# A change to a kernel

A Trainium2 kernel in raw Bass. Each change is traced through the code before it is run; then its result is given, and at the end why.

## The inputs

From the reference program:

~~~python
D_MODEL = 1024
BATCH = 1
SEQ = 1024
DEPTH = 1
GRID_W = 64
CTX_LEN = 256
EPS = 1e-6
MLA_HEADS = 8
MLA_Q_RANK = 256
MLA_KV_RANK = 128
MLA_NOPE = 64
MLA_ROPE = 32
MLA_V = 64
MLA_SCALE = (MLA_NOPE + MLA_ROPE) ** -0.5
ROPE_BASE = 10000.0
Q_BLOCK = 128
DN_HEADS = 4
DN_DK = 128
DN_DV = 128
DN_QKV = 2 * DN_HEADS * DN_DK + DN_HEADS * DN_DV
CONV_W = 5
CHUNK = 64
N_GROUPS = 4
EXPERTS_PER_GROUP = 8
N_EXPERTS = N_GROUPS * EXPERTS_PER_GROUP
TOP_K = 2
EXPERT_FF = 512
MOE_BLOCK = 128
MIX_WIDTH = MLA_HEADS * MLA_V + DN_HEADS * DN_DV
IN_SPLITS = (MLA_Q_RANK, MLA_KV_RANK, MLA_ROPE, DN_QKV, DN_HEADS * DN_DV, 2 * DN_HEADS, 2 * DN_HEADS)
IN_WIDTH = 2480
kernel_name = "hybrid_mla_gdn_hmoe_diffusion_block"
_drawn_inputs = setup_inputs
def setup_inputs(seed: int = 0) -> dict:
    key = jax.random.key(seed)
    ks = iter(jax.random.split(key, 40))
    nrm = lambda shape, scale: jax.random.normal(next(ks), shape, jnp.float32) * scale
    gain = lambda shape: 1.0 + nrm(shape, 0.02)
    L = DEPTH
    dt = jnp.exp(jax.random.uniform(next(ks), (L, 2, DN_HEADS), jnp.float32,
                                    minval=math.log(1e-3), maxval=math.log(1e-1)))
    a_init = jax.random.uniform(next(ks), (L, 2, DN_HEADS), jnp.float32, minval=1.0, maxval=16.0)
    return {
        "x": nrm((BATCH, SEQ, D_MODEL), 1.0),
        "c": nrm((BATCH, D_MODEL), 1.0),
        "ctx": nrm((BATCH, CTX_LEN, D_MODEL), 1.0),
        "c_ctx": nrm((D_MODEL,), 1.0),
        "w_ada": nrm((L, D_MODEL, 6 * D_MODEL), 0.5 * D_MODEL ** -0.5),
        "b_ada": nrm((L, 6 * D_MODEL), 0.02),
        "norm_mix_pre": gain((L, D_MODEL)),
        "norm_mix_post": gain((L, D_MODEL)),
        "norm_ffn_pre": gain((L, D_MODEL)),
        "norm_ffn_post": gain((L, D_MODEL)),
        "w_in": nrm((L, D_MODEL, IN_WIDTH), D_MODEL ** -0.5),
        "mla_q_norm": gain((L, MLA_Q_RANK)),
        "w_q_up": nrm((L, MLA_Q_RANK, MLA_HEADS * (MLA_NOPE + MLA_ROPE)), MLA_Q_RANK ** -0.5),
        "mla_kv_norm": gain((L, MLA_KV_RANK)),
        "w_kv_up": nrm((L, MLA_KV_RANK, MLA_HEADS * (MLA_NOPE + MLA_V)), MLA_KV_RANK ** -0.5),
        "dn_conv": nrm((L, CONV_W, DN_QKV), CONV_W ** -0.5),
        "dn_A_log": jnp.log(a_init),
        "dn_dt_bias": dt + jnp.log(-jnp.expm1(-dt)),
        "dn_norm": gain((L, DN_DV)),
        "w_out": nrm((L, MIX_WIDTH, D_MODEL), MIX_WIDTH ** -0.5),
        "w_router_group": nrm((L, D_MODEL, N_GROUPS), D_MODEL ** -0.5),
        "b_router_group": nrm((L, N_GROUPS), 0.01),
        "w_router_expert": nrm((L, N_GROUPS, D_MODEL, EXPERTS_PER_GROUP), D_MODEL ** -0.5),
        "b_router_expert": nrm((L, N_GROUPS, EXPERTS_PER_GROUP), 0.01),
        "w_exp_gate": nrm((L, N_EXPERTS, D_MODEL, EXPERT_FF), D_MODEL ** -0.5),
        "w_exp_up": nrm((L, N_EXPERTS, D_MODEL, EXPERT_FF), D_MODEL ** -0.5),
        "w_exp_down": nrm((L, N_EXPERTS, EXPERT_FF, D_MODEL), EXPERT_FF ** -0.5),
    }
def setup_inputs(seed=0):
    import zlib
    import numpy as np
    out = dict(_drawn_inputs(seed))
    spreads = {}
    factors = {'norm_ffn_post': 8.0,
     'mla_q_norm': 5.366,
     'mla_kv_norm': 4.263,
     'b_router_group': 2.687,
     'b_router_expert': 3.29}
    for name, (base, spread) in spreads.items():
        noise = np.random.default_rng([zlib.crc32(name.encode()), seed]).standard_normal(out[name].shape)
        drawn = base * np.exp(spread * noise) if base else spread * noise
        out[name] = __import__('jax').numpy.asarray(drawn.astype(out[name].dtype))
    for name, factor in factors.items():
        out[name] = (out[name] * factor).astype(out[name].dtype)
    return out
~~~

## The kernel

This version passes the check below. Parts that the changes do not touch are left out, as marked.

~~~python
from contextlib import ExitStack
import numpy as np
import concourse.bass as bass
from concourse import mybir
ALU = mybir.AluOpType
ACT = mybir.ActivationFunctionType
AX_X = mybir.AxisListType.X
F32 = mybir.dt.float32
BF16 = mybir.dt.bfloat16
I32 = mybir.dt.int32
U32 = mybir.dt.uint32
P = 128
D = 1024
KT = D // P
SEQ = 1024
CTX = 256
TOK = SEQ + CTX
TT = TOK // P
LT = SEQ // P
EPS = 1e-6
CHUNKS = [(0, 512), (512, 512), (1024, 256)]
H = 8
NOPE, ROPE, VD = 64, 32, 64
QR, KVR = 256, 128
SCALE = (NOPE + ROPE) ** -0.5
WA = QR + KVR + 16
DH = 4
DK = 128
# ... lines 29 to 42 left out
def shape_constants():
    i = np.arange(P)
    c = {}
    ident = np.eye(P)
    tri_f = (i[:, None] <= i[None, :]).astype(float)
    tri_b = (i[:, None] >= i[None, :]).astype(float)
# ... lines 49 to 64 left out
    half = ROPE // 2
# ... lines 66 to 69 left out
    rope = np.zeros((P, SEQ))
# ... lines 71 to 74 left out
class Banks:
    def __init__(self, full, free):
        self.full_sem, self.free_sem = full, free
        self.uses = [0] * 8
        self.freed = [0] * 8
        self.jobs, self.parts = {}, {}
    def plan(self, key, bank, parts=1):
        self.jobs[key] = (bank, self.uses[bank] + 1, self.freed[bank])
        self.parts[key] = parts
        self.uses[bank] += 1
        self.freed[bank] += parts
    def bank(self, key):
        return self.jobs[key][0]
    def acquire(self, pe, key):
        bank, _, before = self.jobs[key]
        if before:
            pe.wait_ge(self.free_sem[bank], before)
        return bank
    def filled(self, ins, key):
        ins.then_inc(self.full_sem[self.jobs[key][0]], 1)
    def await_full(self, eng, key):
        bank, use, _ = self.jobs[key]
        eng.wait_ge(self.full_sem[bank], use)
        return bank
    def release(self, ins, key):
        ins.then_inc(self.free_sem[self.jobs[key][0]], 1)
    def await_read(self, eng, key):
        bank, _, before = self.jobs[key]
        eng.wait_ge(self.free_sem[bank], before + self.parts[key])
class Chain:
    def __init__(self, eng, sem):
        self.eng, self.sem, self.count = eng, sem, 0
# ... lines 107 to 112 left out
        self.tensor, self.size, self.top = tensor, size, 0
    def take(self, *dims):
        n = int(np.prod(dims))
        v = self.tensor[:, self.top:self.top + n]
        self.top += n
        assert self.top <= self.size, self.top
        if len(dims) == 2:
            v = v.rearrange("p (a b) -> p a b", b=dims[1])
        elif len(dims) == 3:
            v = v.rearrange("p (a b c) -> p a b c", b=dims[1], c=dims[2])
        return v
# ... lines 124 to 127 left out
def hybrid_block_kernel(nc, io, stop=99):
    with ExitStack() as ctx:
        sem = lambda name: ctx.enter_context(nc.semaphore(name))
        size = 53200
        arena = Arena(ctx.enter_context(nc.sbuf_tensor("arena", [P, size], F32)), size)
        ps = ctx.enter_context(nc.psum_tensor("ps", [P, 8, 512], F32))
        banks = Banks([sem(f"bank_full{b}") for b in range(8)], [sem(f"bank_read{b}") for b in range(8)])
        dram = lambda name, *shape: nc.dram_tensor(name, shape, F32, kind="Internal").ap()
        take = arena.take
        ident, ones, tri_f, tri_b = (take(P) for _ in range(4))
        base = arena.tensor[:, 0:4 * P]
# ... lines 139 to 142 left out
        c_col = take(2, KT)
        sc_col = take(KT, 2)
        modc = take(6, 2, KT)
        mix_scale = take(2, KT)
        ffn_scale = take(KT)
        eps_col = take(1)
        neg_a, dt_col = take(8), take(8)
        ssx, sdx, rx = take(TT), take(TT), take(TT)
        ss_a, sd_a, r_a = take(TT, 2), take(TT, 2), take(TT, 2)
        ba = take(TT, 16)
        rope = take(SEQ)
        zero = take(P)
        gate = [take(2 * TT * DH) for _ in range(9)]
        g_all, beta, gc, ngc, egc, bege, egl, kdc, gtmp = gate
        persistent_top = arena.top
        z = take(LT, DH * DK)
        qT = take(DH, SEQ)
        kT = take(DH, TOK)
        vT = take(DH, TOK)
# ... lines 162 to 182 stand in the diff
        raw_end = arena.top
        arena.top = max(ada_top + 8 * D, raw_end)
        an = take(2, QR + KVR)
        rope_tmp = an.rearrange("p a b -> p (a b)")
        junk = take(D // 2).bitcast(BF16)
        in_proj_top = arena.top
        gt_rows = rope_tmp[:, 0:2 * P]
        arena.top = mixer_top
# ... lines 191 to 204 left out
        arena.top = z_at
# ... lines 206 to 208 left out
        arena.top = v_at
# ... lines 210 to 213 left out
        arena.top = mixer_top
# ... lines 215 to 228 left out
        def weights(n, at, row, rows=1):
            return arena.tensor[:, bass.ds(slot_of(n) + (at + row * 512), rows * 512)]
        arena.top = v_at + WB
# ... lines 232 to 251 left out
        arena.top = tmp_at
# ... lines 253 to 255 left out
        mark, before = take(LT * E), take(LT * E)
# ... lines 257 to 266 left out
        arena.top = oacc_at
        wo0 = take(KT, 512)
        arena.top = oacc_at
        xg, yo = take(D), take(D)
        arena.top = wo1_at
        xT = take(KT, P)
        hh, hid, hidT = take(FF), take(FF), take(FT, P)
        f_out = take(D)
        def f_at(t, k):
            n = TOPK * t + k
            return wbuf[1][:, n * D:(n + 1) * D] if n < 12 else wbuf[0][:, (n - 12) * D:(n - 11) * D]
# ... lines 278 to 287 stand in the diff
            sem("raw_edge"), sem("conv_done"), sem("silu_done"), sem("sq_done"), sem("norm_done"))
        eps_set = sem("eps_set")
        gate_a, gate_b, gate_c, gate_d, gate_e, gate_f, gate_g = (sem(f"gate_{x}") for x in "abcdefg")
        rows_out, masks_in, dn_start, s_zero = sem("rows_out"), sem("masks_in"), sem("dn_start"), sem("s_zero")
        two = lambda name: [sem(name + x) for x in ("_fwd", "_bwd")]
        rows_in, gm_ready, et_ready, lt_done, u0_ready, nlm_ready, r_ready, o_used = (
            two(x) for x in ("rows_in", "gm_ready", "et_ready", "lt_done", "u0_ready", "nlm_ready", "r_ready", "o_used"))
        att_in, att_set, dn_sq, dn_ss, dn_sd, dn_rn, dn_out = (
            sem(x) for x in ("att_in", "att_set", "dn_sq", "dn_ss", "dn_sd", "dn_rn", "dn_out"))
        q_rot, qb_ready, rden_step = sem("q_rot"), sem("qb_ready"), sem("rden_step")
        wo_in, xr_in, y_sd, y_ss, x2_ss, x2_sd, xn_out, xn2_ready, rt_in, gate1_set, diag_set = (
            sem(x) for x in ("wo_in", "xr_in", "y_sd", "y_ss", "x2_ss", "x2_sd", "xn_out", "xn2_ready", "rt_in", "gate1_set", "diag_set"))
        x2_ready, r_exp, r_expd, r_exp2, r_exp2d, marks_set, ext_set, base_set, flag_set, hot_set, route_set = (
            sem(x) for x in ("x2_ready", "r_exp", "r_expd", "r_exp2", "r_exp2d", "marks_set", "ext_set", "base_set", "flag_set",
                             "hot_set", "route_set"))
        gate_in, up_in, down_in, tok_in, y_out = (sem(x) for x in ("gate_in", "up_in", "down_in", "tok_in", "y_out"))
        xt_full, xt_done, g_full, u_full, hs_done, h_done, ht_full, ht_done, d_full, y_done, idx_set = (
            sem(x) for x in ("xt_full", "xt_done", "g_full", "u_full", "hs_done", "h_done", "ht_full", "ht_done", "d_full", "y_done", "idx_set"))
        zero_out = sem("zero_out")
        f_in = [sem(f"f_in{i}") for i in range(4)]
        pool_tick, sp_tick, f_y0, f_sum, f_ss, f_sd, f_done, all_in = (
            sem(x) for x in ("pool_tick", "sp_tick", "f_y0", "f_sum", "f_ss", "f_sd", "f_done", "all_in"))
        xn_dram, yb_dram = dram("xn_dram", SEQ, D), dram("yb_dram", COLS * P, D)
        gate_rows = dram("gate_rows", 2 * TT * DH, 2 * P)
# ... lines 312 to 317 left out
        def gate_cols(d, c):
            at = (d * TT + c) * DH
            return slice(at, at + DH)
        dn_order = []
        for i in range(TT + 1):
# ... lines 323 to 332 left out
            for level in range(6):
# ... lines 334 to 338 left out
                    both("gQ", i + 1)
                if level == 3:
                    both("gK", i + 1)
                    for lv in range(6):
# ... lines 343 to 367 stand in the diff
                    plan(("qkv", n, i), i + 3 * (n % 2))
            if 1 <= n <= 8:
                for i in range(len(chans(n - 1))):
                    plan(("ss", n - 1, i), 6 + i % 2)
# ... lines 372 to 439 left out
        for u in range(LT + 3):
# ... lines 441 to 443 left out
            if 0 <= u - 2 < LT:
                for half in range(2):
                    plan(("x2T", u - 2, half), 4 + half)
            if 0 <= u - 3 < LT:
                plan(("rt", u - 3), 6 + u % 2)
        for key, b in (("rank", 0), ("count", 1), ("base", 2), ("eid", 3), ("idx", 4)):
            plan((key,), b)
        moe_idle = list(banks.freed)
# ... lines 452 to 464 stand in the diff
            sp.dma_start(conv_w, io["conv_cols"].rearrange("p (n w) -> p n w", w=CONV)).then_inc(small_in, 16)
# ... lines 466 to 504 stand in the diff
            sp.wait_ge(eps_set, 1)
            sp.dma_start(yb_dram[E * P:COLS * P, :].rearrange("(p r) (g c) -> p (r g) c", p=P, c=P),
                         mid(zero, (COLS - E) * KT)).then_inc(zero_out, 16)
            for i in range(TT):
                for d in range(2):
# ... lines 510 to 512 left out
                    sp.dma_start(rows[:, d].rearrange("p h c -> p (h c)"),
                                 gate_rows[r0:r0 + DH, :].rearrange("h c -> (h c)").partition_broadcast(P)).then_inc(rows_in[d], 16)
            banks.await_full(sp, ("tv", TT - 1, 1))
            banks.await_full(sp, ("tv", TT - 1, 0))
            sp.dma_start(w_q, io["w_q_up4"].rearrange("(k p) n -> p k n", p=P)).then_inc(att_in, 16)
            sp.dma_start(w_k, io["w_k_up"]).then_inc(att_in, 16)
            sp.dma_start(w_v, io["w_v_up"]).then_inc(att_in, 16)
# ... lines 520 to 523 left out
            sp.dma_start(wo1, w_out[:, :, 512:D]).then_inc(wo_in, 16)
            sp.dma_start(w_rt, io["w_router"].rearrange("(p j) n -> p j n", j=KT)).then_inc(rt_in, 16)
            sp.dma_start(b_rt, io["b_router"].partition_broadcast(P)).then_inc(rt_in, 16)
            sp.dma_start(route, io["k_route"]).then_inc(rt_in, 16)
# ... lines 528 to 532 left out
            def load_expert(e, n, first):
                for w, at, k, read, landed in ((io["w_exp_gate"], 0, KT, g_full, gate_in), (io["w_exp_up"], UP_AT, KT, u_full, up_in),
                                               (io["w_exp_down"], DOWN_AT, FT, d_full, down_in)):
                    src = w[0][bass.ds(e, 1)].rearrange("a (p j) f -> (a p) (j f)", j=k)
# ... lines 537 to 542 left out
                    sp.dma_start(dst, src).then_inc(landed, 16)
# ... lines 544 to 560 left out
            out = io["out"].rearrange("a t d -> (a t) d")
            for t in range(LT):
                sp.wait_ge(f_done, t + 1)
                sp.dma_start(out[t * P:(t + 1) * P, :], x2[:, t]).then_inc(all_in, 16)
# ... lines 565 to 612 stand in the diff
                    banks.filled(ins, ("A", t))
                if t >= 1:
                    s = t - 1
                    pe.wait_ge(an_ready, s + 1)
                    b = banks.acquire(pe, ("AT", s))
# ... lines 618 to 642 stand in the diff
                    for i, (c0, cn) in enumerate(chans(n)):
                        b = banks.acquire(pe, ("qkv", n, i))
                        for k in range(KT):
                            ins = pe.matmul(ps[:, b, 0:cn], w_c[:, n % 3, k, :], hT[:, k, c0:c0 + cn], start=(k == 0), stop=(k == KT - 1))
                        banks.filled(ins, ("qkv", n, i))
# ... lines 648 to 880 left out
                hidden(n, False)
                down(n)
                turn_hidden(n)
            down(blocks)
# ... lines 885 to 926 stand in the diff
                    if n >= 2:
                        act.wait_ge(conv_done, n - 1)
                    for i, (c0, cn) in enumerate(chans(n)):
                        b = banks.await_full(act, ("qkv", n, i))
                        o = HALO + c0 + (2 * HALO if i == 2 else 0)
# ... lines 932 to 939 left out
                if n < 12:
                    act.wait_ge(conv_done, n + 1)
                    if n < 8:
                        width = SEQ if n < DH else CW
                        act.activation(acc[:, n % 2, 0:width], acc[:, n % 2, 0:width], ACT.Silu).then_inc(silu_done, 1)
                    else:
                        act.activation(vT[:, n - 8, 0:SEQ], acc[:, n % 2, 0:SEQ], ACT.Silu)
                        act.activation(vT[:, n - 8, SEQ:TOK], acc[:, n % 2, SEQ + 2 * HALO:CW], ACT.Silu).then_inc(silu_done, 1)
            for stage, i, d, level in dn_order:
                if stage == "gQ":
                    act.wait_ge(gm_ready[d], i + 1)
                    at = gate_cols(d, chunk_of(i, d)).start
# ... lines 952 to 955 left out
                elif stage == "tr":
                    b = banks.await_full(act, ("tk", i, d))
                    at = gate_cols(d, chunk_of(i, d)).start
# ... lines 959 to 967 left out
            for item in att:
# ... lines 969 to 991 left out
                elif kind == "dt":
                    b = banks.await_full(act, item + (0,))
                    banks.release(act.activation(mixT[:, 4:8, h * P:(h + 1) * P], ps[:, b, :].rearrange("p (a b) -> p a b", b=P), ACT.Copy,
                                                 scale=dn_gain[:, 0:1]), item + (0,))
# ... lines 996 to 1003 left out
            for u in range(LT + 3):
# ... lines 1005 to 1016 left out
                if 0 <= u - 2 < LT:
                    t = u - 2
                    b = banks.await_full(act, ("x2T", t, 0))
                    for j in range(4):
                        ins = act.activation(h2T[:, t % 2, j, :], ps[:, b, j * P:(j + 1) * P], ACT.Identity,
                                             bias=modc[:, 3, 0, j:j + 1], scale=ffn_scale[:, j:j + 1])
# ... lines 1023 to 1027 left out
            def modulate_half():
                for j in range(4):
                    ins = act.activation(xT[:, j, :], ps[:, 0, j * P:(j + 1) * P], ACT.Identity,
                                         bias=modc[:, 3, 0, j:j + 1], scale=ffn_scale[:, j:j + 1])
# ... lines 1032 to 1055 left out
            act.sem_inc(y_done, 3)
            act.sem_inc(y_out, 16)
# ... lines 1058 to 1069 left out
            for t in range(LT):
                act.wait_ge(f_in[t % 4], 16 * TOPK * (t // 4 + 1))
                act.activation(f_at(t, 0), f_at(t, 0), ACT.Copy, scale=cw[:, 0, t:t + 1]).then_inc(f_y0, 1)
                if t >= 1:
                    square_sum(t - 1)
            square_sum(LT - 1)
        @block.gpsimd
        def _(pool):
# ... lines 1078 to 1083 stand in the diff
            for n in range(8):
                width = SEQ if n < DH else CW
                pool.wait_ge(silu_done, n + 1)
                if n >= 1:
# ... lines 1088 to 1167 left out
            with pool.Fori(1, blocks + 1) as n:
                pool.wait_ge(xt_full, n)
                pool.sem_inc(pool_tick, 1)
                gather(bass.ds(n, 1), n + (made + 1))
            pool.wait_ge(y_out, 16 * blocks + 16)
            pool.sem_inc(pool_tick, 1)
# ... lines 1174 to 1180 left out
        def _(dve):
            step = Chain(dve, dve_step)
            def x_norm(t):
                dve.wait_ge(x_sd, t + 1)
                step(dve.reciprocal(rx[:, t:t + 1], sdx[:, t:t + 1]))
                dve.tensor_scalar(x_ring[:, t % 3, :], x_ring[:, t % 3, :], rx[:, t:t + 1], None, ALU.mult).then_inc(xn_ready, 1)
            def mod_out(m):
                b = banks.await_full(dve, ("mod", m))
# ... lines 1189 to 1236 stand in the diff
            over_t = lambda ap: ap.rearrange("p (s h) -> p s h", s=2).unsqueeze(2).to_broadcast([P, 2, TT, DH])
            dve.tensor_tensor(flat4(g_all), by_dir(ba[:, :, 8:16]), over_t(dt_col), ALU.add).then_inc(gate_a, 1)
            dve.wait_ge(gate_a, 1)
            dve.scalar_tensor_tensor(gtmp, g_all, -1.0, g_all, ALU.mult, ALU.min).then_inc(gate_c, 1)
# ... lines 1241 to 1243 left out
            step(dve.tensor_scalar(ba[:, :, 0:8], ba[:, :, 0:8], 1.0, None, ALU.add))
            step(dve.reciprocal(ba[:, :, 0:8], ba[:, :, 0:8]))
            step(dve.tensor_copy(flat4(beta), by_dir(ba[:, :, 0:8])))
            dve.wait_ge(gate_d, 1)
# ... lines 1248 to 1253 stand in the diff
            dve.tensor_scalar(ngc, ps[:, b, 0:n80], -1.0, None, ALU.mult)
            step(dve.tensor_copy(egl, ps[:, b, P:P + n80]))
            banks.release(dve.tensor_tensor(kdc, ps[:, b, P:P + n80], gc, ALU.subtract), ("gc",))
            banks.await_read(dve, ("gc",))
            dve.sem_inc(gate_f, 1)
            b = banks.await_full(dve, ("gT",))
            banks.release(dve.tensor_copy(gt_rows[0:n80, :], ps[0:n80, b, 0:2 * P]), ("gT",))
# ... lines 1261 to 1339 left out
                        banks.release(dve.tensor_tensor(o1[:, d], o1[:, d], ps[:, b, :], ALU.add), ("I", i, d))
# ... lines 1341 to 1457 left out
            banks.release(dve.tensor_copy(end_col[0:E, :], ps[0:E, b, 64:65]), ("base",))
# ... lines 1459 to 1531 left out
def lay_out(inputs):
# ... lines 1533 to 1535 left out
    q, kv, kr, qkv, zz, b, g = np.split(w_in, np.cumsum([256, 128, 32, 1536, 512, 8, 8])[:-1].tolist(), axis=1)
# ... lines 1537 to 1549 left out
def kernel(**inputs):
# ... lines 1551 to 1555 left out
    io, feed = {}, {}
    for name, a in arrays.items():
        feed[f"in_{name}"] = a
        io[name] = nc.dram_tensor(f"in_{name}", a.shape, mybir.dt.from_np(a.dtype), kind="ExternalInput").ap()
    io["out"] = nc.dram_tensor("out", (1, SEQ, D), F32, kind="ExternalOutput").ap()
# ... lines 1561 to 1563 left out
~~~

## The check

Each version is built for the chip and then run in the instruction-level simulator with its race detector on. The run must end, and the outputs must be finite and agree with the reference within bounds. A version can fail by a data race, a semaphore race, a deadlock, NaN or inf, wrong values, a read of memory that it has not written, or a refusal by the build. The simulator fills memory that was never written with NaN and refuses most reads of bytes that still belong to an earlier tile.

## Change 1, to the kernel above

~~~diff
--- before.py
+++ after.py
@@ -162,21 +162,27 @@
         qnT = take(2, SEQ)
         kvnT = take(TOK)
         krT = take(TOK)
+        w_ada_of = lambda at: arena.tensor[:, at:at + KT * D].rearrange("p (a b) -> p a b", b=D)
+        w_ada_1, w_ada_2 = w_ada_of(persistent_top), w_ada_of(persistent_top + KT * D)
+        mod_rows_at = persistent_top + 2 * KT * D
+        mod_rows = arena.tensor[:, mod_rows_at:mod_rows_at + 2 * D].rearrange("p (a b) -> p a b", b=D)
+        assert mod_rows_at + 2 * D <= persistent_top + LT * DH * DK + DH * (SEQ + 2 * TOK)
         mixer_top = arena.top
         hT = take(KT, TOK)
         w_a = take(KT, WA)
-        w_r = take(KT, P)
-        after_wr = arena.top
+        after_wa = arena.top
         arena.top = mixer_top + KT * TOK
         w_z = take(KT, DH * DK)
-        arena.top = max(arena.top, after_wr)
+        arena.top = max(arena.top, after_wa)
         ring_top = arena.top
         x_ring = take(3, D)
         arena.top = ring_top
         w_c = take(3, KT, P)
+        w_r = w_c[:, 2]
         ada_top = arena.top
-        w_ada = take(2, 4, D)
+        w_ada_0 = take(KT, D)
         arena.top = ada_top
+        w_ada = [w_ada_0, w_ada_1, w_ada_2]
         raw = take(2, RAW)
         acc = take(2, CW)
         sq, rn = take(CW), take(CW)
@@ -278,10 +284,11 @@
         dve_step, act_step, pool_step = sem("dve_step"), sem("act_step"), sem("pool_step")
         consts_in, small_in = sem("consts_in"), sem("small_in")
         x_in = [sem(f"x_in{i}") for i in range(3)]
-        ada_in = [sem(f"ada_in{i}") for i in range(2)]
+        ada_in = [sem(f"ada_in{i}") for i in range(8)]
+        c_in, ada_summed = sem("c_in"), [sem(f"ada_summed{m}") for m in range(2, 6)]
         wr_in, wa_in, wz_in = sem("wr_in"), sem("wa_in"), sem("wz_in")
         wc_in = [sem(f"wc_in{i}") for i in range(3)]
-        silu_c, ada_used = sem("silu_c"), sem("ada_used")
+        silu_c = sem("silu_c")
         x_sd, xn_ready, mix_mod = sem("x_sd"), sem("xn_ready"), sem("mix_mod")
         a_sd, an_ready = sem("a_sd"), sem("an_ready")
         raw_edge, conv_done, silu_done, sq_done, norm_done = (
@@ -343,25 +350,37 @@
                         both("nlm", i + 1, lv)
                 if level < 5:
                     both("T", i, level)
+        M2_AT = 4
         plan = banks.plan
-        plan(("mod", 0), 6)
-        plan(("mod", 1), 7)
-        for t in range(TT):
+        def plan_x(t):
             for half in range(2):
                 plan(("xT", t, half), 2 * (t % 2) + half)
-        for n in range(3):
-            plan(("kr", n), 4 + n % 2)
+        for m in range(2):
+            for half in range(2):
+                plan(("row", m, half), 4 + 2 * m + half)
+        plan_x(0)
+        plan_x(1)
+        for m in range(2):
+            plan(("mod", m), 4 + m)
         for t in range(TT + 1):
+            if t + 2 < TT:
+                plan_x(t + 2)
             if t < TT:
                 plan(("A", t), 6 + t % 2)
             if t >= 1:
                 plan(("AT", t - 1), 4 + (t - 1) % 2)
-        for m in range(2, 6):
-            plan(("mod", m), m % 4)
-        plan(("gc",), 4)
-        plan(("gT",), 5)
+            if t == M2_AT:
+                plan(("mod", 2), 4)
+        for n in range(3):
+            plan(("kr", n), n)
+        for m in range(3, 6):
+            plan(("mod", m), (m + 1) % 4 + 4 * (m == 3))
         for t in range(LT):
             plan(("z", t), 4 + t % 4)
+            if t == 3:
+                plan(("gc",), 0)
+            if t == 5:
+                plan(("gT",), 1)
         for n in range(13):
             if n < 12:
                 for i in range(len(chans(n))):
@@ -452,13 +471,25 @@
         block = ctx.enter_context(nc.Block())
         @block.sync
         def _(sp):
-            sp.dma_start(base, io["k_base"]).then_inc(consts_in, 16)
             for i, name in enumerate(("c", "c_ctx")):
                 src = io[name] if name == "c_ctx" else io[name].rearrange("a d -> (a d)")
-                sp.dma_start(c_col[:, i, :], src.rearrange("(p j) -> p j", j=KT)).then_inc(small_in, 16)
+                sp.dma_start(c_col[:, i, :], src.rearrange("(p j) -> p j", j=KT)).then_inc(c_in, 16)
+            def load_x(t):
+                src = io["x"].rearrange("a t d -> (a t) d") if t < LT else io["ctx"].rearrange("a t d -> (a t) d")
+                at = t if t < LT else t - LT
+                if t >= 3:
+                    banks.await_full(sp, ("xT", t - 3, 1))
+                sp.dma_start(x_ring[:, t % 3, :], src[at * P:(at + 1) * P, :]).then_inc(x_in[t % 3], 16)
+            ada = io["w_ada"].rearrange("a (p j) n -> (a p) j n", j=KT)
+            for q in range(4):
+                m, half = q // 2, q % 2
+                sp.dma_start(w_ada[m][:, 4 * half:4 * half + 4, :], ada[:, 4 * half:4 * half + 4, m * D:(m + 1) * D]).then_inc(ada_in[q], 16)
+            sp.dma_start(base, io["k_base"]).then_inc(consts_in, 16)
+            load_x(0)
             sp.dma_start(b_ada, io["b_ada"].rearrange("a (m p j) -> (a p) m j", p=P, j=KT)).then_inc(small_in, 16)
             for i, name in enumerate(("norm_mix_pre", "norm_mix_post", "norm_ffn_pre", "norm_ffn_post")):
                 sp.dma_start(gains[:, i, :], io[name].rearrange("a (p j) -> (a p) j", j=KT)).then_inc(small_in, 16)
+            load_x(1)
             sp.dma_start(q_gain, io["q_gain_cols"]).then_inc(small_in, 16)
             sp.dma_start(kv_gain, io["mla_kv_norm"].rearrange("a (p j) -> (a p) j", j=1)).then_inc(small_in, 16)
             sp.dma_start(dn_gain, io["dn_norm"].rearrange("a (p j) -> (a p) j", j=1)).then_inc(small_in, 16)
@@ -466,39 +497,35 @@
             sp.dma_start(neg_a, io["dn_A_log"].rearrange("a s h -> (a s h)").partition_broadcast(P)).then_inc(small_in, 16)
             sp.dma_start(dt_col, io["dn_dt_bias"].rearrange("a s h -> (a s h)").partition_broadcast(P)).then_inc(small_in, 16)
             sp.dma_start(rope, io["k_rope"]).then_inc(small_in, 16)
-            def load_x(t):
-                src = io["x"].rearrange("a t d -> (a t) d") if t < LT else io["ctx"].rearrange("a t d -> (a t) d")
-                at = t if t < LT else t - LT
-                if t >= 3:
-                    banks.await_full(sp, ("xT", t - 3, 1))
-                sp.dma_start(x_ring[:, t % 3, :], src[at * P:(at + 1) * P, :]).then_inc(x_in[t % 3], 16)
-            ada = io["w_ada"].rearrange("a (p j) n -> (a p) j n", j=KT)
-            def load_ada(q):
-                m, half = q // 2, q % 2
-                if q >= 2:
-                    sp.wait_ge(ada_used, q - 1)
-                sp.dma_start(w_ada[:, q % 2], ada[:, 4 * half:4 * half + 4, m * D:(m + 1) * D]).then_inc(ada_in[q % 2], 16)
-            load_x(0)
-            load_x(1)
             load_x(2)
-            for q in range(4):
-                load_ada(q)
-            sp.dma_start(w_r, io["w_in_r"].rearrange("(p j) n -> p j n", j=KT)).then_inc(wr_in, 16)
             sp.dma_start(w_a, io["w_in_a"].rearrange("(p j) n -> p j n", j=KT)).then_inc(wa_in, 16)
+            sp.dma_start(w_ada[2], ada[:, :, 2 * D:3 * D]).then_inc(ada_in[4], 16)
+            def load_ada(m):
+                sp.dma_start(w_ada[m % 3], ada[:, :, m * D:(m + 1) * D]).then_inc(ada_in[m + 2], 16)
             for t in range(3, TT):
                 load_x(t)
-            for q in range(4, 12):
-                load_ada(q)
+                if t in (5, 7):
+                    m = (t - 5) // 2
+                    banks.await_full(sp, ("row", m, 1))
+                    load_ada(m + 3)
+                if t - 3 == M2_AT + 1:
+                    banks.await_full(sp, ("mod", 2))
+                    load_ada(5)
+            banks.await_full(sp, ("xT", TT - 2, 1))
+            sp.dma_start(w_r, io["w_in_r"].rearrange("(p j) n -> p j n", j=KT)).then_inc(wr_in, 16)
             banks.await_full(sp, ("A", TT - 1))
             sp.dma_start(w_z, io["w_in_z"].rearrange("(p j) n -> p j n", j=KT)).then_inc(wz_in, 16)
-            banks.await_read(sp, ("gT",))
-            sp.dma_start(gate_rows, gt_rows[0:2 * TT * DH, :]).then_inc(rows_out, 16)
             banks.await_full(sp, ("xT", TT - 1, 1))
             for n in range(12):
+                if n == 2:
+                    banks.await_full(sp, ("kr", 2))
                 if n >= 3:
                     banks.await_full(sp, ("qkv", n - 3, len(chans(n - 3)) - 1))
                 sp.dma_start(w_c[:, n % 3], io["w_in_qkv"].rearrange("(p j) n -> p j n", j=KT)[:, :, n * P:(n + 1) * P])\
                   .then_inc(wc_in[n % 3], 16)
+                if n == 2:
+                    banks.await_read(sp, ("gT",))
+                    sp.dma_start(gate_rows, gt_rows[0:2 * TT * DH, :]).then_inc(rows_out, 16)
             sp.dma_start(masks, io["k_masks"].rearrange("p (a b) -> p a b", b=P)).then_inc(masks_in, 16)
             banks.await_full(sp, ("qkv", 11, 2))
             sp.wait_ge(rows_out, 16)
@@ -565,48 +592,55 @@
             sp.wait_ge(all_in, 16 * LT)
         @block.tensor
         def _(pe):
-            def mods(m):
+            def mod_rows_of(m):
+                for half in range(2):
+                    banks.acquire(pe, ("row", m, half))
+                for k in range(KT):
+                    if k % 4 == 0:
+                        pe.wait_ge(ada_in[2 * m + k // 4], 16)
+                    for half in range(2):
+                        ins = pe.matmul(ps[0:2, 4 + 2 * m + half, :], sc_col[:, k, :], w_ada[m][:, k, half * 512:(half + 1) * 512],
+                                        start=(k == 0), stop=(k == KT - 1))
+                        if k == KT - 1:
+                            banks.filled(ins, ("row", m, half))
+            def mod_cols(m):
+                for half in range(2):
+                    banks.await_read(pe, ("row", m, half))
                 b = banks.acquire(pe, ("mod", m))
-                for half in range(2):
-                    q = 2 * m + half
-                    pe.wait_ge(ada_in[q % 2], 16 * (q // 2 + 1))
-                    for k in range(4):
-                        for j in range(KT):
-                            ins = pe.matmul(ps[:, b, 2 * j:2 * j + 2], w_ada[:, q % 2, k, j::KT], sc_col[:, 4 * half + k, :],
-                                            start=(half == 0 and k == 0 and j == 0), stop=(half == 1 and k == 3),
-                                            skip_group_check=True)
-                    if half == 0:
-                        ins.then_inc(ada_used, 1)
+                for j in range(KT):
+                    ins = pe.matmul(ps[:, b, 2 * j:2 * j + 2], mod_rows[0:2, m, j::KT], ident[0:2, 0:2],
+                                    start=(j == 0), stop=True, skip_group_check=True)
                 banks.filled(ins, ("mod", m))
-            def ada_slot_free(m):
-                pe.wait_ge(banks.full_sem[banks.bank(("mod", m))], banks.jobs[("mod", m)][1])
-                pe.sem_inc(ada_used, 1)
-            pe.wait_ge(silu_c, 1)
-            pe.wait_ge(consts_in, 16)
-            for m in range(2):
-                mods(m)
-                ada_slot_free(m)
-            for t in range(TT):
+            def mod_sum(m):
+                pe.wait_ge(ada_summed[m - 2], 1)
+                b = banks.acquire(pe, ("mod", m))
+                for j in range(KT):
+                    ins = pe.matmul(ps[:, b, 2 * j:2 * j + 2], w_ada[m % 3][:, 0, j::KT], ones[:, 0:2],
+                                    start=(j == 0), stop=True, skip_group_check=True)
+                banks.filled(ins, ("mod", m))
+            def turn_x(t):
                 pe.wait_ge(xn_ready, t + 1)
                 for half in range(2):
                     b = banks.acquire(pe, ("xT", t, half))
                     for j in range(4):
                         ins = pe.transpose(ps[:, b, j * P:(j + 1) * P], x_ring[:, t % 3, 4 * half + j::KT], ident)
                     banks.filled(ins, ("xT", t, half))
-            def await_h(t):
-                banks.await_read(pe, ("xT", t, 0))
-                banks.await_read(pe, ("xT", t, 1))
-            pe.wait_ge(wr_in, 16)
-            for n, (c0, cn) in enumerate(CHUNKS):
-                for t in range(c0 // P, (c0 + cn) // P):
-                    await_h(t)
-                b = banks.acquire(pe, ("kr", n))
-                for k in range(KT):
-                    ins = pe.matmul(ps[:, b, 0:cn], w_r[:, k, :], hT[:, k, c0:c0 + cn], start=(k == 0), stop=(k == KT - 1))
-                banks.filled(ins, ("kr", n))
-            pe.wait_ge(wa_in, 16)
+            pe.wait_ge(silu_c, 1)
+            for m in range(2):
+                mod_rows_of(m)
+            pe.wait_ge(consts_in, 16)
+            turn_x(0)
+            turn_x(1)
+            for m in range(2):
+                mod_cols(m)
             for t in range(TT + 1):
+                if t + 2 < TT:
+                    turn_x(t + 2)
                 if t < TT:
+                    if t == 0:
+                        pe.wait_ge(wa_in, 16)
+                    for half in range(2):
+                        banks.await_read(pe, ("xT", t, half))
                     b = banks.acquire(pe, ("A", t))
                     for k in range(KT):
                         ins = pe.matmul(ps[:, b, 0:WA], hT[:, k, t * P:(t + 1) * P], w_a[:, k, :], start=(k == 0), stop=(k == KT - 1))
@@ -618,25 +652,34 @@
                     for j in range(3):
                         ins = pe.transpose(ps[:, b, j * P:(j + 1) * P], an[:, s % 2, j * P:(j + 1) * P], ident)
                     banks.filled(ins, ("AT", s))
-            for m in range(2, 6):
-                mods(m)
-                ada_slot_free(m)
-            pe.wait_ge(gate_e, 1)
-            b = banks.acquire(pe, ("gc",))
-            n = TT * DH
-            for d, tri in enumerate((tri_f, tri_b)):
-                pe.matmul(ps[:, b, d * n:(d + 1) * n], tri, g_all[:, d * n:(d + 1) * n], start=(d == 0), stop=True, skip_group_check=True)
-            banks.filled(pe.matmul(ps[:, b, P:P + 2 * n], ones, g_all, start=False, stop=True, skip_group_check=True), ("gc",))
-            pe.wait_ge(gate_f, 1)
-            b = banks.acquire(pe, ("gT",))
-            pe.transpose(ps[0:2 * n, b, 0:P], gc, ident)
-            banks.filled(pe.transpose(ps[0:2 * n, b, P:2 * P], beta, ident), ("gT",))
+                if t == M2_AT:
+                    mod_sum(2)
+            pe.wait_ge(wr_in, 16)
+            for n, (c0, cn) in enumerate(CHUNKS):
+                b = banks.acquire(pe, ("kr", n))
+                for k in range(KT):
+                    ins = pe.matmul(ps[:, b, 0:cn], w_r[:, k, :], hT[:, k, c0:c0 + cn], start=(k == 0), stop=(k == KT - 1))
+                banks.filled(ins, ("kr", n))
+            for m in range(3, 6):
+                mod_sum(m)
             pe.wait_ge(wz_in, 16)
             for t in range(LT):
                 b = banks.acquire(pe, ("z", t))
                 for k in range(KT):
                     ins = pe.matmul(ps[:, b, :], hT[:, k, t * P:(t + 1) * P], w_z[:, k, :], start=(k == 0), stop=(k == KT - 1))
                 banks.filled(ins, ("z", t))
+                n = TT * DH
+                if t == 3:
+                    pe.wait_ge(gate_e, 1)
+                    b = banks.acquire(pe, ("gc",))
+                    for d, tri in enumerate((tri_f, tri_b)):
+                        pe.matmul(ps[:, b, d * n:(d + 1) * n], tri, g_all[:, d * n:(d + 1) * n], start=(d == 0), stop=True, skip_group_check=True)
+                    banks.filled(pe.matmul(ps[:, b, P:P + 2 * n], ones, g_all, start=False, stop=True, skip_group_check=True), ("gc",))
+                if t == 5:
+                    pe.wait_ge(gate_f, 1)
+                    b = banks.acquire(pe, ("gT",))
+                    pe.transpose(ps[0:2 * n, b, 0:P], gc, ident)
+                    banks.filled(pe.transpose(ps[0:2 * n, b, P:2 * P], beta, ident), ("gT",))
             for n in range(13):
                 if n < 12:
                     pe.wait_ge(wc_in[n % 3], 16 * (n // 3 + 1))
@@ -885,42 +928,51 @@
         @block.scalar
         def _(act):
             step = Chain(act, act_step)
-            act.wait_ge(small_in, 16 * 14)
+            act.wait_ge(c_in, 32)
             act.wait_ge(eps_set, 1)
             act.activation(sc_col.rearrange("p k w -> p w k"), c_col, ACT.Silu).then_inc(silu_c, 1)
-            step(act.activation(neg_a, neg_a, ACT.Exp))
             def x_stats(t):
                 act.wait_ge(x_in[t % 3], 16 * (t // 3 + 1))
                 step(act.activation(junk, x_ring[:, t % 3, :], ACT.Square, scale=D ** -0.5, accum_out=ssx[:, t:t + 1]))
                 act.activation(sdx[:, t:t + 1], ssx[:, t:t + 1], ACT.Sqrt, bias=eps_col).then_inc(x_sd, 1)
             x_stats(0)
+            x_stats(1)
+            for m in range(2):
+                b = banks.await_full(act, ("row", m, 0))
+                banks.release(act.activation(mod_rows[0:2, m, 0:512], ps[0:2, b, :], ACT.Copy), ("row", m, 0))
             act.wait_ge(mix_mod, 1)
-            for t in range(TT):
-                if t + 1 < TT:
-                    x_stats(t + 1)
-                w = 0 if t < LT else 1
-                b = banks.await_full(act, ("xT", t, 0))
-                for j in range(4):
-                    ins = act.activation(hT[:, j, t * P:(t + 1) * P], ps[:, b, j * P:(j + 1) * P], ACT.Identity,
-                                         bias=modc[:, 0, w, j:j + 1], scale=mix_scale[:, w, j:j + 1])
-                banks.release(ins, ("xT", t, 0))
-            for t in range(TT):
-                b = banks.await_full(act, ("A", t))
-                step(act.activation(junk[:, 0:QR], ps[:, b, 0:QR], ACT.Square, scale=QR ** -0.5, accum_out=ss_a[:, t, 0:1]))
-                step(act.activation(junk[:, 0:KVR], ps[:, b, QR:QR + KVR], ACT.Square, scale=KVR ** -0.5, accum_out=ss_a[:, t, 1:2]))
-                act.activation(sd_a[:, t, :], ss_a[:, t, :], ACT.Sqrt, bias=eps_col).then_inc(a_sd, 1)
+            for t in range(TT + 1):
+                if t + 2 < TT:
+                    x_stats(t + 2)
+                if t < TT:
+                    w = 0 if t < LT else 1
+                    b = banks.await_full(act, ("xT", t, 0))
+                    for j in range(4):
+                        ins = act.activation(hT[:, j, t * P:(t + 1) * P], ps[:, b, j * P:(j + 1) * P], ACT.Identity,
+                                             bias=modc[:, 0, w, j:j + 1], scale=mix_scale[:, w, j:j + 1])
+                    banks.release(ins, ("xT", t, 0))
+                if t >= 1:
+                    s = t - 1
+                    b = banks.await_full(act, ("A", s))
+                    step(act.activation(junk[:, 0:QR], ps[:, b, 0:QR], ACT.Square, scale=QR ** -0.5, accum_out=ss_a[:, s, 0:1]))
+                    step(act.activation(junk[:, 0:KVR], ps[:, b, QR:QR + KVR], ACT.Square, scale=KVR ** -0.5, accum_out=ss_a[:, s, 1:2]))
+                    act.activation(sd_a[:, s, :], ss_a[:, s, :], ACT.Sqrt, bias=eps_col).then_inc(a_sd, 1)
+            act.wait_ge(small_in, 16 * 12)
+            step(act.activation(neg_a, neg_a, ACT.Exp))
             act.wait_ge(gate_a, 1)
             act.activation(ba[:, :, 0:8], ba[:, :, 0:8], ACT.Exp, scale=-1.0).then_inc(gate_b, 1)
             act.wait_ge(gate_c, 1)
             step(act.activation(gtmp, gtmp, ACT.Exp))
             act.activation(gtmp, gtmp, ACT.Ln, bias=ones[:, 0:1]).then_inc(gate_d, 1)
+            for m in range(3, 6):
+                banks.await_full(act, ("mod", m))
+            for t in range(LT):
+                b = banks.await_full(act, ("z", t))
+                banks.release(act.activation(z[:, t, :], ps[:, b, :], ACT.Silu), ("z", t))
             act.wait_ge(gate_f, 1)
             act.activation(egc, gc, ACT.Exp)
             act.activation(egl, egl, ACT.Exp)
             act.activation(kdc, kdc, ACT.Exp).then_inc(gate_g, 1)
-            for t in range(LT):
-                b = banks.await_full(act, ("z", t))
-                banks.release(act.activation(z[:, t, :], ps[:, b, :], ACT.Silu), ("z", t))
             act.wait_ge(raw_edge, 1)
             for n in range(13):
                 if n < 12:
@@ -1078,6 +1130,17 @@
             step = Chain(pool, pool_step)
             pool.memset(zero, 0.0)
             pool.memset(eps_col, EPS).then_inc(eps_set, 1)
+            pool.wait_ge(silu_c, 1)
+            for m in (2, 4):
+                w = w_ada[m % 3]
+                pool.wait_ge(ada_in[m + 2], 16)
+                for k in range(KT):
+                    step(pool.tensor_scalar(w[:, k, :], w[:, k, :], sc_col[:, k, 0:1], None, ALU.mult))
+                    if k >= 1:
+                        ins = pool.tensor_tensor(w[:, 0, :], w[:, 0, :], w[:, k, :], ALU.add)
+                        if k < KT - 1:
+                            step(ins)
+                ins.then_inc(ada_summed[m - 2], 1)
             banks.await_full(pool, ("mod", 5))
             step(pool.memset(raw.rearrange("p a b -> p (a b)"), 0.0))
             pool.sem_inc(raw_edge, 1)
@@ -1189,48 +1252,57 @@
                 banks.release(dve.tensor_tensor(modc[:, m], ps[:, b, 0:2 * KT].rearrange("p (j w) -> p w j", w=2),
                                                 mid(b_ada[:, m, :], 2), ALU.add), ("mod", m))
             x_norm(0)
+            x_norm(1)
+            for m in range(2):
+                b = banks.await_full(dve, ("row", m, 1))
+                banks.release(dve.tensor_copy(mod_rows[0:2, m, 512:D], ps[0:2, b, :]), ("row", m, 1))
+            dve.wait_ge(small_in, 16 * 12)
             for m in range(2):
                 mod_out(m)
             banks.await_read(dve, ("mod", 1))
             dve.scalar_tensor_tensor(mix_scale, modc[:, 1], 1.0, mid(gains[:, 0, :], 2), ALU.add, ALU.mult).then_inc(mix_mod, 1)
             dve.wait_ge(mix_mod, 1)
-            for t in range(TT):
-                if t + 1 < TT:
-                    x_norm(t + 1)
-                w = 0 if t < LT else 1
-                b = banks.await_full(dve, ("xT", t, 1))
-                for j in range(4):
-                    ins = dve.tensor_scalar(hT[:, 4 + j, t * P:(t + 1) * P], ps[:, b, j * P:(j + 1) * P],
-                                            mix_scale[:, w, 4 + j:5 + j], modc[:, 0, w, 4 + j:5 + j], ALU.mult, ALU.add)
-                banks.release(ins, ("xT", t, 1))
-            for n, (c0, cn) in enumerate(CHUNKS):
-                b = banks.await_full(dve, ("kr", n))
-                if n < 2:
-                    step(dve.tensor_tensor(krT[64:96, c0:c0 + cn], ps[64:96, b, 0:cn], rope[64:96, c0:c0 + cn], ALU.mult))
-                    banks.release(dve.tensor_tensor(rope_tmp[64:96, 0:cn], ps[96:128, b, 0:cn], rope[96:128, c0:c0 + cn], ALU.mult), ("kr", n))
-                    banks.await_read(dve, ("kr", n))
-                    step(dve.tensor_tensor(krT[64:96, c0:c0 + cn], krT[64:96, c0:c0 + cn], rope_tmp[64:96, 0:cn], ALU.add))
-                else:
-                    banks.release(dve.tensor_copy(krT[64:96, c0:c0 + cn], ps[64:96, b, 0:cn]), ("kr", n))
-            for t in range(TT + 1):
+            for t in range(TT + 2):
+                if t + 2 < TT:
+                    x_norm(t + 2)
                 if t < TT:
-                    b = banks.await_full(dve, ("A", t))
-                    dve.wait_ge(a_sd, t + 1)
-                    step(dve.reciprocal(r_a[:, t, :], sd_a[:, t, :]))
-                    if t >= 2:
-                        banks.await_full(dve, ("AT", t - 2))
-                    dve.tensor_scalar(an[:, t % 2, 0:QR], ps[:, b, 0:QR], r_a[:, t, 0:1], None, ALU.mult)
-                    dve.tensor_scalar(an[:, t % 2, QR:], ps[:, b, QR:QR + KVR], r_a[:, t, 1:2], None, ALU.mult).then_inc(an_ready, 1)
-                    banks.release(dve.tensor_copy(ba[:, t, :], ps[:, b, QR + KVR:WA]), ("A", t))
-                if t >= 1:
+                    w = 0 if t < LT else 1
+                    b = banks.await_full(dve, ("xT", t, 1))
+                    for j in range(4):
+                        ins = dve.tensor_scalar(hT[:, 4 + j, t * P:(t + 1) * P], ps[:, b, j * P:(j + 1) * P],
+                                                mix_scale[:, w, 4 + j:5 + j], modc[:, 0, w, 4 + j:5 + j], ALU.mult, ALU.add)
+                    banks.release(ins, ("xT", t, 1))
+                if 0 <= t - 1 < TT:
                     s = t - 1
+                    b = banks.await_full(dve, ("A", s))
+                    dve.wait_ge(a_sd, s + 1)
+                    step(dve.reciprocal(r_a[:, s, :], sd_a[:, s, :]))
+                    if s >= 2:
+                        banks.await_full(dve, ("AT", s - 2))
+                    dve.tensor_scalar(an[:, s % 2, 0:QR], ps[:, b, 0:QR], r_a[:, s, 0:1], None, ALU.mult)
+                    dve.tensor_scalar(an[:, s % 2, QR:], ps[:, b, QR:QR + KVR], r_a[:, s, 1:2], None, ALU.mult).then_inc(an_ready, 1)
+                    banks.release(dve.tensor_copy(ba[:, s, :], ps[:, b, QR + KVR:WA]), ("A", s))
+                if t >= 2:
+                    s = t - 2
                     b = banks.await_full(dve, ("AT", s))
                     if s < LT:
                         for j in range(2):
                             dve.tensor_scalar(qnT[:, j, s * P:(s + 1) * P], ps[:, b, j * P:(j + 1) * P], q_gain[:, j:j + 1], None, ALU.mult)
                     banks.release(dve.tensor_scalar(kvnT[:, s * P:(s + 1) * P], ps[:, b, QR:QR + KVR], kv_gain[:, 0:1], None, ALU.mult), ("AT", s))
-            for m in range(2, 6):
-                mod_out(m)
+                if t == M2_AT + 1:
+                    mod_out(2)
+                if 3 <= t < 11:
+                    m, k0 = (3, 2 * (t - 3)) if t < 7 else (5, 2 * (t - 7))
+                    w = w_ada[m % 3]
+                    if k0 == 0:
+                        dve.wait_ge(ada_in[m + 2], 16)
+                        step(dve.tensor_scalar(w[:, 0, :], w[:, 0, :], sc_col[:, 0, 0:1], None, ALU.mult))
+                    for k in range(max(k0, 1), k0 + 2):
+                        ins = dve.scalar_tensor_tensor(w[:, 0, :], w[:, k, :], sc_col[:, k, 0:1], w[:, 0, :], ALU.mult, ALU.add)
+                        if k < KT - 1:
+                            step(ins)
+                    if k0 + 2 == KT:
+                        ins.then_inc(ada_summed[m - 2], 1)
             banks.await_read(dve, ("A", TT - 1))
             by_dir = lambda ap: ap.rearrange("p t (s h) -> p s t h", s=2)
             flat4 = lambda ap: ap.rearrange("p (s t h) -> p s t h", s=2, h=DH)
@@ -1248,6 +1320,17 @@
             step(dve.tensor_tensor(g_all, g_all, gtmp, ALU.add))
             step(dve.tensor_tensor(flat4(gtmp), flat4(g_all), over_t(neg_a), ALU.mult))
             dve.tensor_scalar(g_all, gtmp, -1.0, None, ALU.mult).then_inc(gate_e, 1)
+            for n, (c0, cn) in enumerate(CHUNKS):
+                b = banks.await_full(dve, ("kr", n))
+                if n < 2:
+                    step(dve.tensor_tensor(krT[64:96, c0:c0 + cn], ps[64:96, b, 0:cn], rope[64:96, c0:c0 + cn], ALU.mult))
+                    banks.release(dve.tensor_tensor(rope_tmp[64:96, 0:cn], ps[96:128, b, 0:cn], rope[96:128, c0:c0 + cn], ALU.mult), ("kr", n))
+                    banks.await_read(dve, ("kr", n))
+                    step(dve.tensor_tensor(krT[64:96, c0:c0 + cn], krT[64:96, c0:c0 + cn], rope_tmp[64:96, 0:cn], ALU.add))
+                else:
+                    banks.release(dve.tensor_copy(krT[64:96, c0:c0 + cn], ps[64:96, b, 0:cn]), ("kr", n))
+            for m in range(3, 6):
+                mod_out(m)
             b = banks.await_full(dve, ("gc",))
             n80 = 2 * TT * DH
             step(dve.tensor_copy(gc, ps[:, b, 0:n80]))
~~~

### Trace

1. Hunks in order.
 - Layout: three 8192-word `w_ada` buffers (two over z/qT/kT/vT, one at `ada_top`), `mod_rows`, and `w_r` moved into `w_c[:, 2]`.
 - Semaphores: `ada_in` becomes 8; `c_in` and four `ada_summed` are new; `ada_used` is gone.
 - Bank plan: new `row` keys; xT, A, AT, mod, kr, z, gc and gT are reordered.
 - SP: DMA order and load waits.
 - PE: rows, `mod_cols`, `mod_sum`, and the interleaved loop.
 - ACT: the `small_in` wait moves, loops merge, z comes before the gate exps.
 - Pool: sums m=2 and m=4.
 - DVE: merged loop, sums m=3 and m=5, kr and `mod_out` moved.

2. Space. z 4096 + qT 4096 + kT 5120 + vT 5120 = 18432 words. Two w_ada (16384) plus `mod_rows` (2048) also make 18432, so the assert holds exactly. `w_ada_0` is 8·1024 words, as the old `take(2, 4, D)` was. Dropping w_r from its old place takes the start of the ring from 4224 to 4096 words past hT, which is the end of w_z. Everything after it moves down 128 words, so nothing grows. The `masks` address is in left-out lines and is not judged. Printed semaphores total about 143 of the 256 on the core, of which some are reserved.

3. Counters. `small_in`: b_ada 1, gains 4, q/kv/dn gains 3, conv_w, neg_a, dt_col, rope: 12, matching `16 * 12`. `c_in` has two DMAs and waits for 32. `ada_in[0..3]` are the halves, `[4]` is m=2, and `m + 2` gives 5, 6, 7. Each is used once, so 16 means the whole transfer has landed.

4. Who lost the early `small_in` wait? DVE gets its own before `mod_out(0)`, covering b_ada, gains, q_gain, kv_gain, dt_col and rope. ACT waits before `neg_a`. Pool reaches conv work after `mod 5` full, which depends on DVE's m=5 sum, after DVE's wait. The constants: PE waits `consts_in` before `turn_x(0)`, and ACT's use of `ones` follows through xT. `mod_rows_of` needs only `sc_col`, guarded by `silu_c`.

5. Row arithmetic. `sc_col[:, k, :]` is [128,2] stationary and w is [128,512] moving, so `ps[0:2, b, :]` is one bank, with start at k=0. Bank for (m, half) is 4+2m+half, matching the plan. ACT copies half 0 and DVE half 1, from different banks. `mod_cols` waits for both reads, then multiplies [2,128] by `ident[0:2, 0:2]` to give [128,2] per j. Only j=0 has start; as the Trainium skill's PSUM page says, that clears the bank's bits on the written quadrants, so j=1..7 overwrite their own columns. Layout p·8+j agrees with b_ada's `(m p j)`.

6. `mod_sum`: the products by `sc_col[:, k, 0:1]` are summed into `w[:, 0]`, then `ones[:, 0:2]` sums partitions. Both columns then hold the value for c, where column 1 used to hold ctx. Is column 1 read for m≥2? Printed readers use `modc[:, 3, 0, ...]`, and `ffn_scale` is `take(KT)`, a single set. The output covers latent tokens only. Other readers are left out; nothing printed reads column 1.

7. Summation hazards. Pool: every instruction is stepped except the k=7 add, which carries `ada_summed`. DVE: k0=0 does the multiply then k=1; k0=2, 4, 6 cover 2..7; k=7 carries the increment. m=3 runs at t=3..6 and m=5 at t=7..10. Operands are SBUF, all starting at partition 0, legal on both engines.

8. Buffer reuse. `load_ada(3)` overwrites `w_ada_0` after `row(0,1)` full, the last matmul reading it; the skill's TensorE page has matmuls complete in program order. `load_ada(4)` waits `row(1,1)`. `load_ada(5)` waits `mod 2` full, which follows Pool's sum and PE's read of buffer 2.
 z overlies buffer 1: ACT awaits mod 3, 4 and 5 full before the z loop. raw overlies buffer 0: Pool awaits mod 5 full, issued after mod 3. vT over `mod_rows` is written only after qkv n≥8.

9. `w_r` in slot 2. x tiles there are t=2, 5, 8. SP waits `("xT", TT - 2, 1)`, t=8, so PE has read it, and ACT and DVE came before that. w_c n=2 waits `kr 2` full. w_c 0 and 1 wait `xT(9,1)`. w_z over w_a waits `A(9)` full.

10. Plan against PE order. Rows 4..7, xT0 on 0/1, xT1 on 2/3, mod0 on 4, mod1 on 5; then per t: xT(t+2), A(t), AT(t-1), and mod 2 on bank 4 at t=4. Then kr 0, 1, 2; mod 3 on 4, mod 4 on 1, mod 5 on 2; z on 4..7 with gc on 0 after z3 and gT on 1 after z5. PE issues in that same order.

11. Deadlock, first trips. ACT does x_stats 0 and 1 then row copies; DVE x_norm 0 and 1 then row copies; PE rows, turn 0 and 1, `mod_cols`. At t=0 `turn_x(2)` waits for xT0 to be read, needing `mix_mod`, which is already reachable.
 Middle: PE t=4 `mod_sum(2)` waits only on Pool. DVE t=5 reads it after A(4) and AT(3). PE t=5 AT(4) on bank 4 waits for that read and for `an_ready` 5, both from DVE t=5. SP holds `load_x(9)` behind mod 2, but x9 is first needed at t=7. DVE t=3 waits `ada_in[5]`, issued after `load_x(5)`, which needs xT2, turned at PE t=0. DVE t=7 waits `ada_in[7]`, issued after xT5 and mod 2, both already due.

12. Tail. DVE reaches gate_e with ACT's gate_b/gate_d, which need no PE. Then kr, mods, gc. PE mod 4 waits for kr 1's read, z0 for mod 3's read, z4 for ACT's release of z0. Could ACT, now waiting gate_f after z, block it? gate_f comes from DVE after gc (PE after z3), and PE t=5 waits on DVE alone. No cycle. SP's gT wait needs only loads already issued.

13. `rope_tmp` shares `an`: kr now comes after DVE has awaited AT(9) full. `gt_rows` is written after the kr steps on DVE. DVE reads A(s) only after `a_sd`, so ACT and DVE do not share that bank at once.

14. Weighing: no fault found. The riskiest access is z, qT, kT and vT memory doubling as weight buffers; `banks.await_full(act, ("mod", m))` for m 3..5 closes it for z. What remains open is unseen lines: readers of ctx's column for m≥2, and addresses shifted by 128 words. The forecast is a pass.

Verdict before the run: it passes the check (chance of passing: 88 in 100).

### Result

The version passed the check.

## Why change 1 passed

A near version was refused by the build:

~~~text
ValueError: I-8707: Engine Pool is invalid for TensorScalarPtr instruction. Must be DVE. A scalar_tensor_tensor runs only on the Vector engine (DVE), and the compiler refuses the program. Use nc.vector.scalar_tensor_tensor
  line 1631, in kernel: hybrid_block_kernel(nc, io)
  line 1128, in hybrid_block_kernel: @block.gpsimd
  line 1139, in _: ins = pool.scalar_tensor_tensor(w[:, 0, :], w[:, k, :], sc_col[:, k, 0:1], w[:, 0, :], ALU.mult, ALU.add)
~~~

From that version to this one (the hunks that bear on the fault; 3 others are left out):

~~~diff
--- before.py
+++ after.py
@@ -613,5 +613,5 @@
                 banks.filled(ins, ("mod", m))
             def mod_sum(m):
-                pe.wait_ge(ada_summed, m - 1)
+                pe.wait_ge(ada_summed[m - 2], 1)
                 b = banks.acquire(pe, ("mod", m))
                 for j in range(KT):
~~~

The likeliest break was the engine for the modulation sums. The near version summed on Pool with `pool.scalar_tensor_tensor(...)`; its loop is not printed, and that all four sums ran there is inferred from its one counter, waited at `m - 1`. The build refused exactly that line: "Engine Pool is invalid for TensorScalarPtr instruction. Must be DVE." The rule comes from the message.

In the passing version Pool takes only m=2 and m=4, and each step after k=0 becomes `pool.tensor_scalar` into `w[:, k, :]` followed by `pool.tensor_tensor` into `w[:, 0, :]`. The fused form survives only as `dve.scalar_tensor_tensor`, for m=3 (t=3 to 6) and m=5 (t=7 to 10).

Because two engines now finish sums independently, the single counter waited at `m - 1` would no longer say whose sum was ready. `pe.wait_ge(ada_summed[m - 2], 1)` gives each m its own semaphore. That a shared counter would fail here is not run.

Within each chain `step(...)` orders every instruction except the k=7 add, which carries the `ada_summed` increment.

Buffer reuse holds as well: `load_ada(5)` follows `banks.await_full(sp, ("mod", 2))`, and ACT awaits mods 3, 4 and 5 before writing z.

On a chip. No chip run of this version is shown, and a pass in the simulator leaves that open.

The trace in hindsight. The forecast was right. Step 7 decided it, but it settled legality with "legal on both engines" by looking at memory and start partition, without naming which opcode Pool runs; that is the point the near version fails on.

False in step 11: "waits only on Pool". `mod_sum` also calls `banks.acquire` on bank 4, last used by AT(2), which DVE releases at t=4. No cycle follows.

False in step 12: "PE t=5 waits on DVE alone". z5 takes bank 5, which ACT frees after z1; ACT is then still in its z loop, so this closes too.

The counts of 143 semaphores and 12 `small_in` transfers hold. The pass settles, for the simulator, step 14's doubts about ctx's column and the shifted addresses, which rested on left-out lines.

To carry over. When a sum is moved to Pool, check each opcode against that engine and not only its operands: `scalar_tensor_tensor` builds only on DVE. When the work is then split over two engines, check that each producer's result has its own semaphore, or that every increment a wait on a shared one does not count is ordered after that wait or after the increments it counts.
